# A change to a kernel

A Trainium2 kernel in raw Bass. Each change is traced through the code before it is run; then its result is given, and at the end why.

## The inputs

From the reference program:

~~~python
D_MODEL = 1024
BATCH = 1
SEQ = 128
DEPTH = 1
DEC_BATCH = 1
DEC_SEQ = 512
PAST_LEN = 128
GRID_W = 64
CHUNK = 128
EPS = 1e-6
N_MOD = 6
N_BRANCH = 2
SSD_HEADS = 16
SSD_HEAD_DIM = 64
SSD_WIDTH = SSD_HEADS * SSD_HEAD_DIM
SSD_STATE = 128
SSD_GROUPS = 4
CONV_K = 3
CONV_CH = SSD_WIDTH + 2 * SSD_GROUPS * SSD_STATE
MLSTM_HEADS = 4
MLSTM_HEAD_DIM = 256
MLSTM_WIDTH = MLSTM_HEADS * MLSTM_HEAD_DIM
PEER_HEADS = 8
PEER_KEY_DIM = 256
PEER_N_KEYS = 128
PEER_TOPK = 16
PEER_EXPERTS = PEER_N_KEYS * PEER_N_KEYS
PEER_BLOCK = 128
IN_SPLITS = (SSD_WIDTH, CONV_CH, 2 * SSD_HEADS, MLSTM_WIDTH, MLSTM_WIDTH, MLSTM_WIDTH, MLSTM_WIDTH, 4 * MLSTM_HEADS, N_BRANCH * D_MODEL)
IN_COLS = SSD_WIDTH + CONV_CH + 2 * SSD_HEADS + 4 * MLSTM_WIDTH + 4 * MLSTM_HEADS + N_BRANCH * D_MODEL
kernel_name = 'bidir_ssd_mlstm_peer_prefix_step'
~~~

The reference program's inputs, by name, type and shape:

~~~text
x_prompt: float32 [1, 128, 1024]
x_sample: float32 [1, 512, 1024]
c: float32 [1, 1024]
state_ssd: float32 [1, 1, 2, 16, 64, 128]
state_mlstm_c: float32 [1, 1, 2, 4, 256, 256]
state_mlstm_n: float32 [1, 1, 2, 4, 256]
state_mlstm_m: float32 [1, 1, 2, 4]
c_ctx: float32 [1024]
w_mod: float32 [1, 1024, 6144]
b_mod: float32 [1, 6144]
g_mix_pre: float32 [1, 1024]
g_mix_post: float32 [1, 1024]
g_ffn_pre: float32 [1, 1024]
g_ffn_post: float32 [1, 1024]
w_in: float32 [1, 1024, 9264]
conv_w: float32 [1, 3, 2048]
conv_b: float32 [1, 2048]
ssd_a_log: float32 [1, 2, 16]
ssd_dt_bias: float32 [1, 2, 16]
ssd_d: float32 [1, 2, 16]
ssd_norm_g: float32 [1, 1024]
w_ssd_out: float32 [1, 1024, 1024]
mlstm_i_bias: float32 [1, 2, 4]
mlstm_f_bias: float32 [1, 2, 4]
mlstm_norm_g: float32 [1, 1024]
w_mlstm_out: float32 [1, 1024, 1024]
w_out: float32 [1, 1024, 1024]
peer_w_q: float32 [1, 1024, 2048]
peer_keys1: float32 [1, 128, 128]
peer_keys2: float32 [1, 128, 128]
peer_u: float32 [1, 16384, 1024]
peer_v: float32 [1, 16384, 1024]
~~~

## The kernel

This version passes the check below. Parts that the changes do not touch are left out, as marked.

~~~python
from contextlib import ExitStack
import concourse.bass as bass
from concourse import mybir
P = 128
D = 1024
KT = D // P
BLOCKS = 5
CHUNKS = BLOCKS - 1
TOK = BLOCKS * P
LAT = CHUNKS * P
GRID_W = 64
EPS = 1e-6
HS, PS, NG = 16, 64, 4
HM, DM = 4, 256
CE = DM + 1
HP, TOPK = 8, 16
# ... lines 17 to 21 left out
F32 = mybir.dt.float32
# ... lines 23 to 26 left out
G_N = 232
R_ALOG, R_DTB, R_SKIP, R_IB, R_FB, R_M0 = 0, 32, 64, 96, 104, 112
R_N = 120
# ... lines 30 to 35 stand in the diff
def semaphores(nc, ctx, prefix=""):
    taken = []
    def sem(name):
        taken.append(nc.alloc_semaphore(prefix + name))
        return taken[-1]
    def give_back():
        nc.clear_and_free_semaphores(taken)
        nc.all_engine_barrier()
    ctx.callback(give_back)
    return sem
def row(ap):
    return ap.rearrange("o p f -> p (o f)")
CONSTANTS = 11
def constants(nc, t, ready):
# ... lines 50 to 57 left out
    nc.gpsimd.affine_select(out=t["ident"][:, :], in_=t["ones"][:, :], pattern=[[-1, P]], compare_op=ALU.is_equal,
                            fill=0.0, base=0, channel_multiplier=1).then_inc(ready, 1)
    nc.gpsimd.tensor_copy(t["iota"][:, :], t["iota_i"][:, :]).then_inc(ready, 1)
    pool.wait_ge(ready, 6)
    nc.gpsimd.tensor_scalar(t["maskF"][:, :], t["triF"][:, :], 1.0, -NEG, ALU.subtract, ALU.mult).then_inc(ready, 1)
    nc.gpsimd.tensor_scalar(t["maskB"][:, :], t["triB"][:, :], 1.0, -NEG, ALU.subtract, ALU.mult).then_inc(ready, 1)
# ... lines 64 to 87 stand in the diff
        @block.gpsimd
        def _(pool):
            constants(nc, t, const_ready)
# ... lines 91 to 106 stand in the diff
            nc.scalar.activation(sig[:, :, :], cv[:, :, :], ACT.Sigmoid).then_inc(sig_ready, 1)
            for b in range(BLOCKS):
                act.wait_ge(x_in[b], 16)
                nc.scalar.activation(sq[:, :], x[:, b, :], ACT.Square, accum_out=ss[:, b:b + 1])
                act.drain()
            act.sem_inc(sums_ready, 1)
            act.wait_ge(ms_ready, 1)
            nc.scalar.activation(root[:, :], ss[:, :], ACT.Sqrt).then_inc(root_ready, 1)
            for n in range(2 * BLOCKS):
# ... lines 116 to 126 stand in the diff
        @block.tensor
        def _(pe):
# ... lines 129 to 138 stand in the diff
            pe.wait_ge(const_ready, CONSTANTS)
            for n in range(2 * BLOCKS):
                b, half = n // 2, n % 2
                pe.wait_ge(scaled, b + 1)
                if n >= 4:
                    pe.wait_ge(moved, n - 3)
                for i in range(4):
# ... lines 146 to 172 stand in the diff
            nc.vector.reciprocal(rstd[:, :], root[:, :])
            dve.drain()
# ... lines 175 to 184 stand in the diff
def gate_scalars(nc, t, sb, sem, bank):
    NS, NM = 2 * HS, 2 * HM
    W = NS + NM
    raw, nabs, y, u, lnu = [sb("gt_" + n, [P, BLOCKS, W]) for n in ("raw", "nabs", "y", "u", "lnu")]
    a, fb = sb("gt_a", [P, NS]), sb("gt_fb", [P, NM])
    sums, rest = sb("gt_sums", [P, BLOCKS, NS]), sb("gt_rest", [P, BLOCKS, NS])
    at = lambda start, n: bank[:, start:start + BLOCKS * n].rearrange("p (b n) -> p b n", n=n)
    ps, pt, pm = at(0, NS), at(BLOCKS * NS, NS), (at(2 * BLOCKS * NS, NM), at(2 * BLOCKS * NS + BLOCKS * NM, NM))
    args_ready, exps_ready, ones_added, logs_ready, steps_ready, sums_ready, lists_ready, done = (
        sem("gt_args"), sem("gt_exps"), sem("gt_ones"), sem("gt_logs"), sem("gt_steps"), sem("gt_sums_ready"), sem("gt_lists"), sem("gt_done"))
    G, sm, rows = t["gates"], t["small"], t["rows"]
# ... lines 196 to 198 left out
    def dve_steps():
# ... lines 200 to 208 left out
        nc.vector.tensor_tensor(nabs[:, :, :], u[:, :, :], raw[:, :, :], ALU.min).then_inc(args_ready, 1)
# ... lines 210 to 233 left out
        dve.sem_inc(steps_ready, 1)
# ... lines 235 to 247 left out
        last = nc.tensor.matmul(pm[1], t["ones"][:, :], G[:, :, G_LF:G_LF + NM], start=True, stop=True)
        last.then_inc(sums_ready, 1)
    def dve_lists():
# ... lines 251 to 259 left out
        dve.sem_inc(lists_ready, 1)
# ... lines 261 to 269 left out
        nc.vector.tensor_tensor(G[:, :, G_WD:G_WD + NS], G[:, :, G_WD:G_WD + NS], G[:, :, G_DT:G_DT + NS], ALU.mult)
    return (dve_steps, dve_lists, dve_weights), (act_steps, act_exponentials), (pe_sums, pe_bank_read)
STREAM = [("big", c) for c in (10, 11, 12, 13, 14, 15, 16, 17, 2, 3)]
# ... lines 273 to 287 stand in the diff
        sc = {"xbcT": sb("s_turned", [P, 16, P]), "L": sb("s_L", [P, 2, 2, 4, P]), "Bt": sb("s_Bt", [P, NG, P]),
              "y": sb("s_y", [P, D]), "hm": sb("s_hm", [P, HM, DM]), "v": sb("s_v", [P, HM, CE])}
# ... lines 290 to 296 left out
        sc["Pc"], sc["PcT"] = [s4[:, i * 512:(i + 1) * 512].rearrange("p (h s) -> p h s", h=HM) for i in range(2)]
        sc.update(small_scan_tiles(sb))
# ... lines 299 to 306 stand in the diff
        big_out = [sem("big_out0"), sem("big_out1")]
        mpar_in, row_ready, row_out = sem("mpar_in"), sem("row_ready"), sem("row_out")
        (dve_steps, dve_lists, dve_weights), (act_steps, act_exponentials), (pe_sums, pe_bank_read) = gate_scalars(
            nc, t, sb, sem, S)
        chunks = [("prompt", 0)] + [("back", b) for b in range(CHUNKS, 1, -1)]
        (sp_scan, sp_scan_end, _, _), pe_scan, act_scan, (dve_scan_init, dve_scan), _ = scan_steps(
            nc, dr, t, sem, sc, A, B, S, chunks, (A[:, 0:512], A[:, 512:1024], S))
        block = ctx.enter_context(nc.Block())
        units = []
        for at, (kind, c) in enumerate(LATER):
            units += [(at, kind, c, b) for b in range(BLOCKS if kind == "big" else 1)]
        end_of = [max(k for k, unit in enumerate(units) if unit[0] == at) + 1 for at in range(len(LATER))]
# ... lines 319 to 331 left out
        def _(sp):
            def load(n):
# ... lines 334 to 338 left out
                elif n >= 10:
                    sp.wait_ge(unit_mm, end_of[n - 10])
                sp.dma_start(w[:, n % 2], dr["w_big"][c] if kind == "big" else dr["w_mod"][MOD_FIRST + c]).then_inc(w_in[n % 2], 16)
            def unit(k):
                at = units[k][0]
                if k == 0 or units[k - 1][0] != at:
                    if at:
                        load(X_CH + Q_CH + at + 1) if X_CH + Q_CH + at + 1 < len(STREAM) else None
                if units[k][1] == "mod":
                    modulation(units[k][2])
            def modulation(i):
                v, half = i // 2, (i % 2) * 512
# ... lines 351 to 354 left out
                sp.dma_start(mpar[:, 0, :], dr["b_mod"][:, 2 * D + i * 512:2 * D + (i + 1) * 512].partition_broadcast(2)).then_inc(mpar_in, 16)
                gain = (1, 1, 2, 3)[v] * D + half
# ... lines 357 to 365 stand in the diff
                if j == 0 and s in (0, 13, 20):
                    for buffer in big_out:
# ... lines 368 to 375 left out
        def _(pool):
            for n in range(X_CH + Q_CH):
                if n < X_CH:
                    pool.wait_ge(x_act, 4 * n + 4)
                    to = dr["xbcT"]
                else:
                    pool.wait_ge(q_tile_free, 4 * (n - X_CH) + 4)
                    to = dr["qkT"]
                for b in range(BLOCKS):
                    pool.dma_start(to[b][:, 4 * (n % 4):4 * (n % 4) + 4, :], big[:, n % 2, :].rearrange("p (m t) -> p m t", t=TOK)[:, :, b * P:(b + 1) * P]
                                   ).then_inc(big_out[n % 2], 16)
            for n, (kind, c) in enumerate(u for u in LATER if u[0] == "big"):
                pool.wait_ge(token_moved, BLOCKS * (n + 1))
                pool.dma_start(dr["proj"].rearrange("b p n -> p b n")[:, :, c * 512:(c + 1) * 512],
                               big[:, n % 2, :].rearrange("p (b n) -> p b n", n=512)).then_inc(big_out[n % 2], 16)
            for j in range(2):
                pool.wait_ge(big_out[j], 16 * (BLOCKS * (X_CH + Q_CH) + COLS_T // 512) // 2)
# ... lines 393 to 403 stand in the diff
                    pe.wait_ge(w_in[j], 16 * (at // 2) + 16)
                for k in range(KT):
                    nc.tensor.matmul(pst[m][:, 0:LAT], w[:, j, k, m * P:(m + 1) * P], hT[:, k, P:TOK], start=(k == 0), stop=(k == KT - 1))
                for k in range(KT):
                    last = nc.tensor.matmul(pst[m][:, LAT:TOK], w[:, j, k, m * P:(m + 1) * P], hT[:, k, 0:P], start=(k == 0), stop=(k == KT - 1))
# ... lines 409 to 418 stand in the diff
                else:
                    pe.wait_ge(q_tile_free, n - 3)
                channel_tile(n, X_CH + n // 4, q_mm)
            def unit(k):
                at, kind, c, b = units[k]
                n = X_CH + Q_CH + at
                if k < 3:
                    pe.wait_ge(q_tile_free, 4 * Q_CH - 1 if k == 0 else 4 * Q_CH)
                else:
                    pe.wait_ge(unit_free, k - 2)
# ... lines 429 to 449 stand in the diff
                to = big[:, j, m * TOK:(m + 1) * TOK]
                if m == 0 and n >= 8:
                    act.wait_ge(big_out[j], 16 * BLOCKS * (n // 8))
                act.wait_ge(acc_ready, n + 1)
                nc.scalar.activation(to[:, P:TOK], acc[:, n % 2, 0:LAT], ACT.Silu)
                nc.scalar.activation(to[:, 0:P], acc[:, n % 2, LAT:TOK], ACT.Silu).then_inc(x_act, 1)
            for n in range(4 * Q_CH):
                j, m = (n // 4) % 2, n % 4
                to = big[:, j, m * TOK:(m + 1) * TOK]
                if m == 0:
                    act.wait_ge(big_out[j], 16 * BLOCKS * (X_CH // 2 + n // 8))
                act.wait_ge(q_mm, n + 1)
                nc.scalar.copy(to[:, P:TOK], pst[m][:, 0:LAT])
                nc.scalar.copy(to[:, 0:P], pst[m][:, LAT:TOK]).then_inc(q_tile_free, 1)
            def token_result(k):
                at, kind, c, b = units[k]
# ... lines 466 to 468 left out
                if b == 0:
                    act.wait_ge(big_out[n % 2], 16 * (BLOCKS * (X_CH + Q_CH) // 2 + n // 2))
                act.wait_ge(unit_mm, k + 1)
                nc.scalar.copy(big[:, n % 2, b * 512:(b + 1) * 512], unit_bank[k % 3])
                act.drain()
                act.sem_inc(token_moved, 1)
                in_order(k)
            def in_order(k):
                if k:
                    act.wait_ge(unit_free, k)
                act.sem_inc(unit_free, 1)
# ... lines 480 to 487 left out
        def _(dve):
            dve.wait_ge(small_moved, 1)
            dve_steps()
            dve.wait_ge(par_in, 32)
            for n in range(4 * X_CH):
# ... lines 493 to 497 left out
                pro = acc[:, n % 2, LAT:TOK]
                tap = lambda i: cw[:, i, n:n + 1]
                nc.vector.tensor_scalar(acc[:, n % 2, :], pst[m][:, 0:TOK], tap(1), tap(3), ALU.mult, ALU.add)
# ... lines 501 to 504 left out
                nc.vector.scalar_tensor_tensor(pro[:, 1:], pst[m][:, LAT:TOK - 1], tap(0), pro[:, 1:], ALU.mult, ALU.add)
                dve.drain()
                nc.vector.scalar_tensor_tensor(grid[:, :, 0:GRID_W - 1], u[:, :, 1:], tap(2), grid[:, :, 0:GRID_W - 1], ALU.mult, ALU.add)
                nc.vector.scalar_tensor_tensor(pro[:, 0:P - 1], pst[m][:, LAT + 1:TOK], tap(2), pro[:, 0:P - 1],
                                               ALU.mult, ALU.add).then_inc(acc_ready, 1)
# ... lines 510 to 522 stand in the diff
                if v != V_SHIFT_F:
                    nc.vector.scalar_tensor_tensor(mpar[:, 0, :], mpar[:, 0, :], 1.0 if v == V_SCALE_F else 0.0, mpar[:, 1, :], ALU.add, ALU.mult)
                    dve.drain()
                dve.sem_inc(row_ready, 1)
            def in_order(k):
                dve.wait_ge(unit_free, k)
                dve.sem_inc(unit_free, 1)
            def unit(k):
                if k == 0:
                    dve_lists()
# ... lines 533 to 540 stand in the diff
def scan_steps(nc, dr, t, sem, w, A, B, S, chunks, mstate_banks, preloaded=False):
    N = len(chunks)
    kinds = [kind for kind, _ in chunks]
# ... lines 544 to 547 left out
    units = [2 * HM * (2 if kind == "prompt" else 1) for kind in kinds]
    first_unit = [sum(units[:j]) for j in range(N)]
    tri_mask, mask = (t["maskF_16"], t["maskB_16"]), (t["maskB"], t["maskF"])
    ident = t["ident"]
    dve, act, pe, sp = nc.vector, nc.scalar, nc.tensor, nc.sync
# ... lines 553 to 557 left out
    half = (B[:, 0:512], B[:, 512:1024])
    own = lambda name: sem("s_" + name)
# ... lines 560 to 574 left out
        kind, b = chunks[j]
# ... lines 576 to 586 left out
        kind, b, full, prior, dirs, steps = of(j)
# ... lines 588 to 647 left out
        kind, b, full, prior, dirs, steps = of(j)
# ... lines 649 to 776 left out
    def act_step(j, s, region_free=None):
        kind, b, full, prior, dirs, steps = of(j)
        g = t["gates"][:, b, :]
        if s == 1:
# ... lines 781 to 785 left out
            nc.scalar.copy(xs[:, :], A[:, :]).then_inc(xs_ready, 1)
            act.wait_ge(B_turned, j + 1)
            nc.scalar.copy(Bt[:, :, :].rearrange("p q n -> p (q n)"), S[:, :]).then_inc(B_ready, 1)
        elif full and s in (3, 5, 7, 9):
# ... lines 790 to 798 left out
        elif s == 17:
# ... lines 800 to 804 left out
            nc.scalar.copy(Kt[:, :, :].rearrange("p h c -> p (h c)"), A[:, :]).then_inc(K_ready, 1)
# ... lines 806 to 813 left out
        elif s == 23 and full:
            act.wait_ge(P_turned, j + 1)
            nc.scalar.copy(PcT[:, :, :].rearrange("p h s -> p (h s)"), S[:, :]).then_inc(PT_ready, 1)
    def dve_init():
# ... lines 818 to 824 left out
        dve.sem_inc(init_ready, 1)
    def dve_step(j, s, region_free=None):
        kind, b, full, prior, dirs, steps = of(j)
# ... lines 828 to 837 left out
        elif s == 2:
# ... lines 839 to 843 left out
            dve.sem_inc(xw_ready, 1)
        elif full and s in (4, 6, 8, 10):
# ... lines 846 to 862 left out
        elif full and s == 12:
# ... lines 864 to 867 left out
            if prior:
                dve.wait_ge(yoff_mm[0], j + 1)
                c = G_EA
                nc.vector.tensor_tensor(per_head(yt[:, :]), per_head(B[:, :]), bc_last(g[:, c:c + HS], PS), ALU.mult).then_inc(yoff_used[0], 1)
            else:
                dve.sem_inc(y_done, 1)
# ... lines 874 to 876 left out
        elif s == 14:
            if kind == "sample":
# ... lines 879 to 881 left out
                nc.vector.tensor_tensor(per_head(yt[:, :]), per_head(A[:, :]), bc_last(g[:, c:c + HS], PS), ALU.mult).then_inc(yoff_used[1], 1)
# ... lines 883 to 889 left out
        elif s == 15:
# ... lines 891 to 897 left out
            if kind == "sample":
                nc.vector.tensor_tensor(y[:, :], y[:, :], yt[:, :], ALU.add)
                dve.drain()
                dve.sem_inc(y_done, 1)
        elif s == 16 and kind == "sample":
# ... lines 903 to 906 left out
            dve.sem_inc(norms_ready, 1)
        elif s == 17:
# ... lines 909 to 917 left out
            dve.sem_inc(E_used, 1)
# ... lines 919 to 921 left out
        elif s == 18:
# ... lines 923 to 939 left out
            dve.sem_inc(args_ready, 1)
        elif s == 20:
# ... lines 942 to 946 left out
            dve.sem_inc(Ks_ready, 1)
# ... lines 948 to 955 left out
        elif full and s == 21:
# ... lines 957 to 975 left out
            dve.sem_inc(P_mixed, 1)
        elif kind == "sample" and s == 22:
# ... lines 978 to 981 left out
            dve.sem_inc(inter_used[0], 1)
        elif kind == "sample" and s == 24:
# ... lines 984 to 987 left out
            dve.sem_inc(inter_used[1], 1)
# ... lines 989 to 995 left out
        last = 25 + (units[j] + 2) // 3
        if 26 <= s <= last:
# ... lines 998 to 1007 left out
            if s == last:
                dve.drain()
                dve.sem_inc(chunk_done, 1)
# ... lines 1011 to 1017 left out
def small_scan_tiles(sb):
    tiles = {n: sb("s_" + n, [P, 2, HM]) for n in ("emax", "me", "mx", "nmx", "mn", "rs", "den", "r", "rw", "mp")}
# ... lines 1020 to 1023 left out
RING, GROUPS = 8, 8
# ... lines 1025 to 1027 left out
PIECES = ((0, 0, 0), (0, 0, 1), (1, 0, 0), (1, 0, 1), (0, 1, 0), (0, 1, 1), (1, 1, 0), (1, 1, 1), (2, 0, 0), (2, 1, 0), (2, 0, 1), (2, 1, 1))
def experts(nc, dr, t):
    with ExitStack() as ctx:
        sb = lambda n, s, d=F32: ctx.enter_context(nc.sbuf_tensor("e_" + n, s, d))
        sem = semaphores(nc, ctx, "e_")
# ... lines 1033 to 1037 left out
        S, S2 = sb("S", [P, 2, P]), sb("S2", [P, 2, P])
# ... lines 1039 to 1041 left out
        pick, pickf = sb("pick", [P, 2, TOPK], U32), sb("pickf", [P, 2, TOPK])
# ... lines 1043 to 1068 left out
        bankA = ctx.enter_context(nc.psum_tensor("e_A", [P, D], F32))
        bankB = ctx.enter_context(nc.psum_tensor("e_B", [P, D], F32))
        bankS = ctx.enter_context(nc.psum_tensor("e_spare", [P, 512], F32))
        const_ready, keys_in, w_in = sem("const_ready"), sem("keys_in"), sem("w_in")
# ... lines 1073 to 1075 left out
        in_slot, slot_free = [sem(f"in_slot{j}") for j in range(RING)], sem("slot_free")
        dots_ready, diag_ready = sem("dots_ready"), sem("diag_ready")
        f_mm, acc_free, ss_ready, ms_ready, root_ready, y_ready, y_out, x1_in, row_in = (
            sem("f_mm"), sem("acc_free"), sem("ss_ready"), sem("ms_ready"), sem("root_ready"), sem("y_ready"), sem("y_out"),
            sem("x1_in"), sem("row_in"))
        branches_in, gates_in, shift_in, x_in, piece_in, piece_mm = (
            sem("branches_in"), sem("gates_in"), sem("shift_in"), sem("x_in"), [sem("piece_in0"), sem("piece_in1")], sem("piece_mm"))
        branch_tanh, y_gated, branch_sums, branch_ms, branch_root, branch_rr, scaled, hn_ready = (
            sem("branch_tanh"), sem("y_gated"), sem("branch_sums"), sem("branch_ms"), sem("branch_root"), sem("branch_rr"),
            sem("scaled"), sem("hn_ready"))
        yn_turned, hn_turned, yT_ready, hT_ready, gates_tanh, mixed, mix_turned, mixT_ready = (
            sem("yn_turned"), sem("hn_turned"), sem("yT_ready"), sem("hT_ready"), sem("gates_tanh"), sem("mixed"),
            sem("mix_turned"), sem("mixT_ready"))
        out_sums, out_ms, out_root, x1_ready, x1_sums, x1_ms, x1_root, h2_ready, x1_out = (
            sem("out_sums"), sem("out_ms"), sem("out_root"), sem("x1_ready"), sem("x1_sums"), sem("x1_ms"), sem("x1_root"),
            sem("h2_ready"), sem("x1_out"))
        (sp_scan, sp_scan_end, load_x, load_qk), pe_scan, act_scan, (dve_scan_init, dve_scan), (chunk_done, P_mixed, Ks_ready, hm_done, yoff_last) = scan_steps(
            nc, dr, t, sem, sc, bankA, bankB, bankS[:, :], [("sample", b) for b in range(1, BLOCKS)],
# ... lines 1094 to 1097 left out
        def interleave(scan, merge, prepare, body, finish, body_first=False):
# ... lines 1099 to 1102 left out
            for m in range(-2, HEADS):
                for n in range(GROUPS):
                    at = (m + 2) * GROUPS + n
# ... lines 1106 to 1119 left out
        def _(sp):
            def mod_row(b, v):
                return dr["mod_rows"][min(b, 1):min(b, 1) + 1, v * D:(v + 1) * D].partition_broadcast(P)
            def piece(p, i):
                n, c, part = PIECES[i]
# ... lines 1125 to 1127 left out
                sp.dma_start(wb[:, i % 2, :, :], dr["w_out3"][n][c][part]).then_inc(piece_in[i % 2], 16)
# ... lines 1129 to 1189 left out
            sp.dma_start(w_head[:, :, :], dr["w_q"][HP - 1]).then_inc(w_in, 16)
# ... lines 1191 to 1203 left out
        def _(act):
            def scan(j, s):
                act_scan(j, s, lambda: act.wait_ge(h2_ready, j + 1))
            def merge(p, x):
# ... lines 1208 to 1213 left out
                elif x == 27:
# ... lines 1215 to 1222 left out
                    act.sem_inc(branch_sums, 1)
# ... lines 1224 to 1235 left out
                elif x in (42, 49):
                    c = (x - 42) // 7
                    act.wait_ge(mix_turned, 2 * p + c + 1)
                    nc.scalar.copy(T8[:, c * 512:(c + 1) * 512], bankA[:, c * 512:(c + 1) * 512]).then_inc(mixT_ready, 1)
                elif x == 54:
# ... lines 1241 to 1243 left out
                    act.sem_inc(out_sums, 1)
# ... lines 1245 to 1247 left out
                elif x == 58:
# ... lines 1249 to 1251 left out
                    act.sem_inc(x1_sums, 1)
# ... lines 1253 to 1255 left out
            def prepare(p, part):
                act.wait_ge(h2_turned, 2 * p + part + 1)
                nc.scalar.copy(flat(h2T[:, 4 * part:4 * part + 4, :]), qs[:, :]).then_inc(h2T_half, 1)
            def block_sum(p):
# ... lines 1260 to 1262 left out
                nc.scalar.copy(f[:, :], acc[:, :]).then_inc(acc_free, 1)
            def squares(p):
# ... lines 1265 to 1267 left out
                act.sem_inc(ss_ready, 1)
# ... lines 1269 to 1284 left out
            def body(m, n):
# ... lines 1286 to 1293 left out
                if c < HEADS and n == 1:
                    act.wait_ge(q_mm, c + 1)
                    nc.scalar.copy(flat(qT[:, :, :]), qs[:, 0:2 * P]).then_inc(q_moved, 1)
                    if c + 1 < HEADS:
                        act.dma_start(w_head[:, :, :], dr["w_q"][c % HP]).then_inc(w_in, 16)
                elif c < HEADS and n == 3:
# ... lines 1300 to 1302 left out
                    nc.scalar.copy(flat(S[:, :, :]), qs[:, 0:2 * P]).then_inc(S_moved, 1)
# ... lines 1304 to 1312 left out
            act.wait_ge(const_ready, 1)
            interleave(scan, merge, prepare, body, finish)
        @block.tensor
        def _(pe):
            ident = t["ident"]
            z512 = zero[:, :].unsqueeze(1).to_broadcast([P, 4, P])
            def product(p, i):
                n, c, part = PIECES[i]
                src = (T[5], T[6], T8)[n]
                to = (bankA, bankB, bankB)[n][:, c * 512:(c + 1) * 512]
# ... lines 1323 to 1359 left out
            def prepare(p, part):
# ... lines 1361 to 1366 left out
                for k in range(4):
                    at = (4 * part + k) * P
# ... lines 1369 to 1387 left out
            def body(m, n):
                c = m + 2
                if c < HEADS:
                    if n == 0:
                        pe.wait_ge(w_in, 16 * c + 16)
# ... lines 1393 to 1416 left out
            pe.wait_ge(const_ready, 1)
            interleave(scan, merge, prepare, body, finish)
        @block.vector
        def _(dve):
# ... lines 1421 to 1424 left out
            def merge(p, x):
# ... lines 1426 to 1430 left out
                elif x == 28:
# ... lines 1432 to 1435 left out
                    dve.sem_inc(branch_ms, 1)
# ... lines 1437 to 1442 left out
                elif x == 33:
                    dve.wait_ge(yn_turned, p + 1)
                    nc.vector.tensor_tensor(T[5][:, :].rearrange("p (k t) -> p k t", t=P), bankA[:, :].rearrange("p (k t) -> p k t", t=P),
                                            bc_last(t["gains"][:, 4, :], P), ALU.mult).then_inc(yT_ready, 1)
                elif x == 34:
                    dve.wait_ge(hn_turned, p + 1)
                    nc.vector.tensor_tensor(T[6][:, :].rearrange("p (k t) -> p k t", t=P), bankB[:, :].rearrange("p (k t) -> p k t", t=P),
                                            bc_last(t["gains"][:, 5, :], P), ALU.mult).then_inc(hT_ready, 1)
# ... lines 1451 to 1459 left out
                elif x == 55:
# ... lines 1461 to 1463 left out
                    dve.sem_inc(out_ms, 1)
# ... lines 1465 to 1472 left out
                elif x == 59:
# ... lines 1474 to 1476 left out
                    dve.sem_inc(x1_ms, 1)
# ... lines 1478 to 1487 left out
            def dot_pair(m, n):
# ... lines 1489 to 1497 left out
                dve.sem_inc(dots_ready, 1)
            def choose(c, n):
# ... lines 1500 to 1508 left out
                elif n == 3:
# ... lines 1510 to 1513 left out
                    dve.sem_inc(scored, 1)
# ... lines 1515 to 1540 left out
            def number_of(c, n):
# ... lines 1542 to 1548 left out
                elif n == 1:
# ... lines 1550 to 1561 left out
                    dve.sem_inc(chosen, 1)
# ... lines 1563 to 1594 left out
            nc.vector.memset(zero[:, :], 0.0).then_inc(const_ready, 1)
            interleave(scan, merge, prepare, body, finish, body_first=True)
def programme(nc, dr):
    with ExitStack() as ctx:
        sb = lambda n, s, d=F32: ctx.enter_context(nc.sbuf_tensor(n, s, d))
        t = {n: sb(n, [P, P]) for n in ("ones", "triF", "triB", "ident", "nident", "maskF", "maskB")}
        t.update({n: sb(n, [P, P], BF16) for n in ("ident_16", "maskF_16", "maskB_16")})
# ... lines 1602 to 1611 stand in the diff
    return np.concatenate(a, axis=axis)
def tiles(w, n=512):
    import numpy as np
    rows, columns = w.shape
    return np.ascontiguousarray(w.reshape(rows // P, P, columns // n, n).transpose(2, 1, 0, 3))
def cols(v):
    import numpy as np
    v = v.reshape(*v.shape[:-1], v.shape[-1] // P, P)
    return np.ascontiguousarray(np.moveaxis(v, -1, 0))
def layout(i):
    import numpy as np
    w = i["w_in"][0]
    z, xbc, dt, q, k, v, o, g, m = np.split(w, np.cumsum([1024, 2048, 32, 1024, 1024, 1024, 1024, 16]), axis=1)
# ... lines 1625 to 1638 stand in the diff
    out["keysT"] = np.ascontiguousarray(np.stack([i["peer_keys1"][0].T, i["peer_keys2"][0].T], axis=1))
    out["peer_uv"] = cat(i["peer_u"][0], i["peer_v"][0])
    out["state_ssd"] = np.ascontiguousarray(i["state_ssd"].reshape(2, 1024, 128).transpose(0, 2, 1))
    c = cat(i["state_mlstm_c"].reshape(2, 4, 2, 128, 256), i["state_mlstm_n"].reshape(2, 4, 2, 128, 1))
    out["state_c"] = np.ascontiguousarray(c.transpose(0, 3, 1, 2, 4)).reshape(2, 128, 8 * 257)
# ... lines 1644 to 1655 left out
    arrays, dr = {}, {}
    for name, a in layout({k: np.asarray(v) for k, v in inputs.items()}).items():
        arrays["in_" + name] = np.ascontiguousarray(a)
        dr[name] = nc.dram_tensor("in_" + name, a.shape, F32, kind="ExternalInput").ap()
    for name, shape in SCRATCH.items():
        dr[name] = nc.dram_tensor("scratch_" + name, shape, F32, kind="Internal").ap()
    for name, shape in OUTPUTS.items():
        dr[name] = nc.dram_tensor(name, shape, F32, kind="ExternalOutput").ap()
# ... lines 1664 to 1670 left out
~~~

## The check

Each version is built for the chip and then run in the instruction-level simulator with its race detector on. The run must end, and the outputs must be finite and agree with the reference within bounds. A version can fail by a data race, a semaphore race, a deadlock, NaN or inf, wrong values, a read of memory that it has not written, or a refusal by the build. The simulator fills memory that was never written with NaN and refuses most reads of bytes that still belong to an earlier tile.

## Change 1, to the kernel above

~~~diff
--- before.py
+++ after.py
@@ -30,6 +30,7 @@
 V_SHIFT_A, V_SCALE_A = range(2)
 V_GATE_A, V_SHIFT_F, V_SCALE_F, V_GATE_F, V_ROWS = range(5)
 MOD_FIRST, MOD_LATER = 2 * D // 512, V_ROWS * D // 512
+MOD_M, MOD_ROWS, SMALL_M = 32, 96, 64
 def bc_last(ap, n):
     shape = list(ap.shape) + [n]
     return ap.unsqueeze(len(ap.shape)).to_broadcast(shape)
@@ -64,24 +65,29 @@
     pool.wait_ge(ready, 8)
     for name in ("ident", "maskF", "maskB"):
         nc.gpsimd.tensor_copy(t[name + "_16"][:, :], t[name][:, :]).then_inc(ready, 1)
-def modulate_and_normalise(nc, dr, t, hT):
+def row_parts(nc, to, cv, w):
+    for k in range(KT):
+        g = k % 3
+        last = nc.tensor.matmul(to[MOD_M * g:MOD_M * (g + 1), :], cv[:, k, :], w[:, k, :], start=(k < 3), stop=(k >= KT - 3))
+    return last
+def modulate_and_normalise(nc, dr, t, hT, ahead):
     with ExitStack() as ctx:
         sb = lambda n, s, d=F32: ctx.enter_context(nc.sbuf_tensor(n, s, d))
         sem = semaphores(nc, ctx)
-        cv, sig = t["cv"], sb("cv_sig", [P, KT, 2])
+        cv, sig = t["cv"], sb("cv_sig", [P, KT, MOD_M])
         wm = sb("wm", [P, MOD_FIRST, KT, 512])
-        bias, gain = sb("mod_bias", [2, 2 * D]), sb("mod_gain", [2, D])
-        raw, vec = sb("mod_raw", [2, 2, 512]), sb("mod_vec", [2, 2, D])
+        bias = sb("mod_bias", [P, 2, KT])
+        parts = sb("mod_parts", [MOD_ROWS, 2, 512])
         cols = sb("mod_cols", [P, 2, KT, 2])
         x, sq = sb("x", [P, BLOCKS, D]), sb("x_sq", [P, D])
         ss, root, rstd = sb("x_ss", [P, BLOCKS]), sb("x_root", [P, BLOCKS]), sb("x_rstd", [P, BLOCKS])
-        row_ps = [ctx.enter_context(nc.psum_tensor(f"mod_ps{i}", [2, 512], F32)) for i in range(2)]
+        row_ps = [ctx.enter_context(nc.psum_tensor(f"mod_ps{i}", [MOD_ROWS, 512], F32)) for i in range(2)]
         col_ps = ctx.enter_context(nc.psum_tensor("mod_cols_ps", [P, 2, KT, 2], F32))
         ps = [ctx.enter_context(nc.psum_tensor(f"turn{i}", [P, 4, P], F32)) for i in range(4)]
         small_in, w_in, x_in = sem("small_in"), [sem(f"mod_w{i}") for i in range(MOD_FIRST)], [sem(f"x_in{b}") for b in range(BLOCKS)]
-        sig_ready, silu_ready, chunk_mm, chunk_out, vec_ready = sem("sig_ready"), sem("silu_ready"), sem("chunk_mm"), sem("chunk_out"), sem("vec_ready")
+        sig_ready, silu_ready, chunk_mm, part_ready, picks_ready = sem("sig_ready"), sem("silu_ready"), sem("chunk_mm"), sem("part_ready"), sem("picks_ready")
         const_ready = sem("const_ready")
-        cols_turned, cols_ready, later_in = sem("cols_turned"), sem("cols_ready"), sem("later_in")
+        cols_summed, cols_ready, later_in = sem("cols_summed"), sem("cols_ready"), sem("later_in")
         sums_ready, ms_ready, root_ready, scaled, turned, moved = (
             sem("sums_ready"), sem("ms_ready"), sem("root_ready"), sem("x_scaled"), sem("x_turned"), sem("h_moved"))
         block = ctx.enter_context(nc.Block())
@@ -91,16 +97,19 @@
         @block.sync
         def _(sp):
             sp.dma_start(cv[:, :, :], dr["cvT"]).then_inc(small_in, 16)
-            sp.dma_start(bias[:, :], dr["b_mod"][:, 0:2 * D].partition_broadcast(2)).then_inc(small_in, 16)
-            sp.dma_start(gain[:, :], dr["gain_rows"][:, 0:D].partition_broadcast(2)).then_inc(small_in, 16)
+            sp.dma_start(bias[:, :, :], dr["b_cols"]).then_inc(small_in, 16)
+            sp.dma_start(t["gains"][:, :, :], dr["gains"]).then_inc(small_in, 16)
             sp.dma_start(wm[:, 0], dr["w_mod"][0]).then_inc(w_in[0], 16)
             for b in range(BLOCKS):
                 sp.dma_start(x[:, b, :], dr["x"][b]).then_inc(x_in[b], 16)
             for n in range(1, MOD_FIRST):
                 sp.dma_start(wm[:, n], dr["w_mod"][n]).then_inc(w_in[n], 16)
-            sp.dma_start(t["gains"][:, :, :], dr["gains"]).then_inc(later_in, 16)
             sp.dma_start(t["rows"][:, :], dr["small_rows"].partition_broadcast(P)).then_inc(later_in, 16)
-            sp.wait_ge(later_in, 32)
+            sp.dma_start(ahead["ws"][:, :, :], dr["w_small"]).then_inc(ahead["par_in"], 16)
+            sp.dma_start(ahead["cw"][:, :, :], dr["convT"]).then_inc(ahead["par_in"], 16)
+            for n in range(2):
+                sp.dma_start(ahead["w"][:, n], dr["w_big"][STREAM[n][1]]).then_inc(ahead["w_in"][n], 16)
+            sp.wait_ge(later_in, 16)
         @block.scalar
         def _(act):
             act.wait_ge(small_in, 48)
@@ -116,11 +125,8 @@
                 b, half = n // 2, n % 2
                 act.wait_ge(turned, n + 1)
                 nc.scalar.copy(hT[:, 4 * half:4 * half + 4, b * P:(b + 1) * P], ps[n % 4][:, :, :]).then_inc(moved, 1)
-            act.wait_ge(cols_turned, 1)
-            nc.scalar.copy(cols[:, :, :, :], col_ps[:, :, :, :])
-            act.drain()
-            act.sem_inc(cols_ready, 1)
-            for k in range(KT // 2):
+            act.wait_ge(cols_ready, 1)
+            for k in range(3):
                 for c, tokens in enumerate((slice(0, P), slice(P, TOK))):
                     nc.scalar.activation(hT[:, k, tokens], hT[:, k, tokens], ACT.Identity,
                                          scale=cols[:, V_SCALE_A, k, c:c + 1], bias=cols[:, V_SHIFT_A, k, c:c + 1])
@@ -129,10 +135,15 @@
             def chunk(n):
                 pe.wait_ge(w_in[n], 16)
                 if n >= 2:
-                    pe.wait_ge(chunk_out, n - 1)
-                for k in range(KT):
-                    last = nc.tensor.matmul(row_ps[n % 2][:, :], cv[:, k, :], wm[:, n, k, :], start=(k == 0), stop=(k == KT - 1))
-                last.then_inc(chunk_mm, 1)
+                    pe.wait_ge(part_ready, n - 1)
+                row_parts(nc, row_ps[n % 2], cv, wm[:, n]).then_inc(chunk_mm, 1)
+            def columns(n):
+                v, half = n // 2, 4 * (n % 2)
+                pe.wait_ge(part_ready, n + 1)
+                for i in range(4):
+                    last = nc.tensor.matmul(col_ps[:, v, half + i, :], parts[:, n % 2, i * P:(i + 1) * P], t["pick"][0:MOD_ROWS, 48:50],
+                                            start=True, stop=True)
+                last.then_inc(cols_summed, 1)
             pe.wait_ge(silu_ready, 1)
             for n in range(MOD_FIRST // 2):
                 chunk(n)
@@ -146,27 +157,29 @@
                     k = 4 * half + i
                     last = nc.tensor.transpose(ps[n % 4][:, i, :], x[:, b, k * P:(k + 1) * P], t["ident"][:, :])
                 last.then_inc(turned, 1)
+            pe.wait_ge(picks_ready, 1)
+            for n in range(MOD_FIRST // 2):
+                columns(n)
             for n in range(MOD_FIRST // 2, MOD_FIRST):
                 chunk(n)
-            pe.wait_ge(vec_ready, MOD_FIRST)
-            for v in (V_SCALE_A, V_SHIFT_A):
-                for k in range(KT):
-                    last = nc.tensor.transpose(col_ps[:, v, k, :], vec[:, v, k * P:(k + 1) * P], t["ident"][0:2, 0:2])
-            last.then_inc(cols_turned, 1)
+            for n in range(MOD_FIRST // 2, MOD_FIRST):
+                columns(n)
         @block.vector
         def _(dve):
             dve.wait_ge(sig_ready, 1)
             nc.vector.tensor_tensor(cv[:, :, :], cv[:, :, :], sig[:, :, :], ALU.mult).then_inc(silu_ready, 1)
-            def vector(n):
-                v, w = n // 2, slice((n % 2) * 512, (n % 2) * 512 + 512)
+            def part(n):
                 dve.wait_ge(chunk_mm, n + 1)
-                nc.vector.tensor_tensor(raw[:, n % 2, :], row_ps[n % 2][:, :], bias[:, n * 512:(n + 1) * 512], ALU.add).then_inc(chunk_out, 1)
-                dve.drain()
-                if v == V_SHIFT_A:
-                    nc.vector.tensor_copy(vec[:, v, w], raw[:, n % 2, :]).then_inc(vec_ready, 1)
-                else:
-                    nc.vector.scalar_tensor_tensor(vec[:, v, w], raw[:, n % 2, :], 1.0, gain[:, w], ALU.add, ALU.mult).then_inc(vec_ready, 1)
-            vector(0)
+                if n >= 2:
+                    dve.wait_ge(cols_summed, n - 1)
+                nc.vector.tensor_copy(parts[:, n % 2, :], row_ps[n % 2][:, :]).then_inc(part_ready, 1)
+            dve.wait_ge(const_ready, CONSTANTS)
+            nc.vector.tensor_tensor(t["pick"][:, 0:48], t["ident"][:, 0:48], t["ident"][:, 64:112], ALU.add)
+            dve.drain()
+            nc.vector.tensor_tensor(t["pick"][:, 48:50], t["ident"][:, 32:34], t["pick"][:, 0:2], ALU.add)
+            dve.drain()
+            dve.sem_inc(picks_ready, 1)
+            part(0)
             dve.wait_ge(sums_ready, 1)
             nc.vector.tensor_scalar(ss[:, :], ss[:, :], 1.0 / D, EPS, ALU.mult, ALU.add).then_inc(ms_ready, 1)
             dve.wait_ge(root_ready, 1)
@@ -175,10 +188,16 @@
             for b in range(BLOCKS):
                 nc.vector.tensor_scalar(x[:, b, :], x[:, b, :], rstd[:, b:b + 1], None, ALU.mult).then_inc(scaled, 1)
             for n in range(1, MOD_FIRST):
-                vector(n)
-            dve.wait_ge(cols_ready, 1)
+                part(n)
+            dve.wait_ge(cols_summed, MOD_FIRST)
+            nc.vector.tensor_tensor(cols[:, :, :, :], col_ps[:, :, :, :], bc_last(bias[:, :, :], 2), ALU.add)
+            dve.drain()
+            nc.vector.scalar_tensor_tensor(cols[:, V_SCALE_A, :, :], cols[:, V_SCALE_A, :, :], 1.0, bc_last(t["gains"][:, 0, :], 2),
+                                           ALU.add, ALU.mult)
+            dve.drain()
+            dve.sem_inc(cols_ready, 1)
             dve.wait_ge(moved, 2 * BLOCKS)
-            for k in range(KT // 2, KT):
+            for k in range(3, KT):
                 for c, tokens in enumerate((slice(0, P), slice(P, TOK))):
                     nc.vector.tensor_scalar(hT[:, k, tokens], hT[:, k, tokens], cols[:, V_SCALE_A, k, c:c + 1],
                                             cols[:, V_SHIFT_A, k, c:c + 1], ALU.mult, ALU.add)
@@ -273,15 +292,15 @@
 for _i, _c in enumerate((0, 1, 4, 5, 6, 7, 8, 9)):
     STREAM += [("big", _c), ("mod", _i)]
 MODULATIONS = MOD_LATER
-def project_and_scan(nc, dr, t, hT):
+def project_and_scan(nc, dr, t, hT, ahead):
     X_CH, Q_CH = 4, 4
     LATER = STREAM[X_CH + Q_CH:]
     with ExitStack() as ctx:
         sb = lambda n, s, d=F32: ctx.enter_context(nc.sbuf_tensor(n, s, d))
         sem = semaphores(nc, ctx)
-        w = sb("w_chunk", [P, 2, KT, 512])
-        ws = sb("w_small", [P, KT, 48])
-        cw = sb("conv_par", [P, 4, 16])
+        w, ws, cw = ahead["w"], ahead["ws"], ahead["cw"]
+        smallT = sb("small_turned", [P, TOK])
+        parts = sb("row_parts", [MOD_ROWS, 512])
         acc = sb("conv_acc", [P, 2, TOK])
         big = sb("tile_out", [P, 2, 4 * TOK])
         mpar = sb("mod_par", [2, 2, 512])
@@ -299,8 +318,9 @@
         pst = [ctx.enter_context(nc.psum_tensor(f"pj{i}", [P, 1024], F32)) for i in range(4)]
         A, B, S = pst[0], pst[1], pst[2][:, 0:512]
         unit_bank = [pst[2][:, 512:1024], pst[3][:, 0:512], pst[3][:, 512:1024]]
-        w_in = [sem("w_in0"), sem("w_in1")]
-        par_in, small_mm, small_moved = sem("par_in"), sem("small_mm"), sem("small_moved")
+        w_in, par_in = ahead["w_in"], ahead["par_in"]
+        small_parts, small_out, small_mm, small_moved = sem("small_parts"), sem("small_out"), sem("small_mm"), sem("small_moved")
+        part_ready, row_mm = sem("row_part_ready"), sem("row_mm")
         x_mm, q_mm, x_tile_free, q_tile_free = sem("x_mm"), sem("q_mm"), sem("x_tile_free"), sem("q_tile_free")
         acc_ready, x_act, unit_mm, unit_free, token_moved, sums_free = (
             sem("acc_ready"), sem("x_act"), sem("unit_mm"), sem("unit_free"), sem("token_moved"), sem("sums_free"))
@@ -357,9 +377,7 @@
                 sp.dma_start(mpar[:, 1, :], dr["gain_rows"][:, gain:gain + 512].partition_broadcast(2)).then_inc(mpar_in, 16)
             def store_row(i):
                 sp.dma_start(dr["mod_rows"][:, i * 512:(i + 1) * 512], mpar[:, 0, :]).then_inc(row_out, 16)
-            sp.dma_start(ws[:, :, :], dr["w_small"]).then_inc(par_in, 16)
-            sp.dma_start(cw[:, :, :], dr["convT"]).then_inc(par_in, 16)
-            for n in range(X_CH + Q_CH + 1):
+            for n in range(2, X_CH + Q_CH + 1):
                 load(n)
             load(X_CH + Q_CH + 1)
             def scan(j, s):
@@ -393,11 +411,16 @@
         @block.tensor
         def _(pe):
             pe.wait_ge(par_in, 32)
-            for b in range(BLOCKS):
+            for bank, tokens in ((unit_bank[0], slice(0, 512)), (unit_bank[1][:, 0:P], slice(512, TOK))):
                 for k in range(KT):
-                    last = nc.tensor.matmul(unit_bank[0][:, b * 48:(b + 1) * 48], hT[:, k, b * P:(b + 1) * P], ws[:, k, :],
-                                            start=(k == 0), stop=(k == KT - 1))
-            last.then_inc(small_mm, 1)
+                    g = SMALL_M * (k % 2)
+                    last = nc.tensor.matmul(bank[g:g + SMALL_M, :], ws[:, k, :], hT[:, k, tokens], start=(k < 2), stop=(k >= KT - 2))
+                last.then_inc(small_parts, 1)
+            def small_columns():
+                pe.wait_ge(small_out, 2)
+                for b in range(BLOCKS):
+                    last = nc.tensor.matmul(unit_bank[2][:, b * 48:(b + 1) * 48], smallT[:, b * P:(b + 1) * P], t["pick"][:, 0:48], start=True, stop=True)
+                last.then_inc(small_mm, 1)
             def channel_tile(n, at, done):
                 j, m = (n // 4) % 2, n % 4
                 if m == 0:
@@ -409,10 +432,14 @@
                 last.then_inc(done, 1)
             for n in range(4 * X_CH):
                 if n == 2:
+                    pe.wait_ge(small_out, 2)
+                elif n == 3:
                     pe.wait_ge(small_moved, 1)
                 if n >= 4:
                     pe.wait_ge(x_tile_free, n - 3)
                 channel_tile(n, n // 4, x_mm)
+                if n == 0:
+                    small_columns()
             for n in range(4 * Q_CH):
                 if n < 4:
                     pe.wait_ge(x_tile_free, 4 * X_CH - 3 + n)
@@ -429,21 +456,31 @@
                 if b == 0:
                     pe.wait_ge(w_in[n % 2], 16 * (n // 2) + 16)
                 to = unit_bank[k % 3]
-                for k8 in range(KT):
-                    if kind == "big":
+                if kind == "big":
+                    for k8 in range(KT):
                         last = nc.tensor.matmul(to, hT[:, k8, b * P:(b + 1) * P], w[:, n % 2, k8, :], start=(k8 == 0), stop=(k8 == KT - 1))
-                    else:
-                        last = nc.tensor.matmul(to[0:2, :], t["cv"][:, k8, :], w[:, n % 2, k8, :], start=(k8 == 0), stop=(k8 == KT - 1))
+                else:
+                    last = row_parts(nc, to, t["cv"], w[:, n % 2])
                 last.then_inc(unit_mm, 1)
+                if k and units[k - 1][1] == "mod":
+                    row_sum(k - 1)
                 if k == 0:
                     pe.wait_ge(q_tile_free, 4 * Q_CH)
                     pe_sums()
                     pe_bank_read()
+            def row_sum(k):
+                pe.wait_ge(part_ready, units[k][2] + 1)
+                nc.tensor.matmul(unit_bank[k % 3][0:2, :], t["pick"][0:MOD_ROWS, 48:50], parts[:, :], start=True, stop=True).then_inc(row_mm, 1)
             weave(unit, pe_scan)
+            row_sum(len(units) - 1)
         @block.scalar
         def _(act):
+            act.wait_ge(small_parts, 1)
+            nc.scalar.copy(smallT[:, 0:512], unit_bank[0]).then_inc(small_out, 1)
+            act.wait_ge(small_parts, 2)
+            nc.scalar.copy(smallT[:, 512:TOK], unit_bank[1][:, 0:P]).then_inc(small_out, 1)
             act.wait_ge(small_mm, 1)
-            nc.scalar.copy(t["small"][:, :, :].rearrange("p b n -> p (b n)"), unit_bank[0][:, 0:48 * BLOCKS]).then_inc(small_moved, 1)
+            nc.scalar.copy(t["small"][:, :, :].rearrange("p b n -> p (b n)"), unit_bank[2][:, 0:48 * BLOCKS]).then_inc(small_moved, 1)
             act_steps()
             for n in range(4 * X_CH):
                 j, m = (n // 4) % 2, n % 4
@@ -510,13 +547,21 @@
                 dve.wait_ge(acc_ready, n + 1)
                 dve.sem_inc(x_tile_free, 1)
             dve_scan_init()
+            def mod_part(k):
+                at, kind, i, b = units[k]
+                if kind != "mod":
+                    return
+                dve.wait_ge(unit_mm, k + 1)
+                if i:
+                    dve.wait_ge(row_mm, i)
+                nc.vector.tensor_copy(parts[:, :], unit_bank[k % 3][0:MOD_ROWS, :]).then_inc(part_ready, 1)
             def mod_result(k):
                 at, kind, i, b = units[k]
                 if kind != "mod":
                     return
                 v = i // 2
                 dve.wait_ge(mpar_in, 32 * i + 32)
-                dve.wait_ge(unit_mm, k + 1)
+                dve.wait_ge(row_mm, i + 1)
                 nc.vector.tensor_tensor(mpar[:, 0, :], unit_bank[k % 3][0:2, :], mpar[:, 0, :], ALU.add)
                 dve.drain()
                 in_order(k)
@@ -533,8 +578,11 @@
                     dve_weights()
                     dve.drain()
                 else:
-                    mod_result(k - 1)
+                    mod_part(k - 1)
+                    if k >= 2:
+                        mod_result(k - 2)
             weave(unit, dve_scan)
+            mod_part(len(units) - 1)
             mod_result(len(units) - 1)
 FULL_STEPS = 32
 BACK_STEPS = (0, 1, 2, 13, 14, 15, 16, 17, 18, 19, 20, 25, 26, 27, 28, 29)
@@ -1602,10 +1650,15 @@
         t["iota_i"], t["iota"] = sb("iota_i", [P, TOPK], mybir.dt.int32), sb("iota", [P, TOPK])
         t["rows"], t["skip"], t["gains"] = sb("rows", [P, R_N]), sb("skip", [P, HS]), sb("gains", [P, 6, KT])
         t["small"], t["gates"] = sb("small", [P, BLOCKS, 48]), sb("gates", [P, BLOCKS, G_N])
-        t["cv"] = sb("cv", [P, KT, 2])
-        with nc.sbuf_tensor("hT", [P, KT, TOK], F32) as hT:
-            modulate_and_normalise(nc, dr, t, hT)
-            project_and_scan(nc, dr, t, hT)
+        t["cv"], t["pick"] = sb("cv", [P, KT, MOD_M]), sb("pick", [P, 50])
+        with ExitStack() as first:
+            held = lambda n, s: first.enter_context(nc.sbuf_tensor(n, s, F32))
+            sem = semaphores(nc, first, "ahead_")
+            hT = held("hT", [P, KT, TOK])
+            ahead = {"w": held("w_chunk", [P, 2, KT, 512]), "ws": held("w_small", [P, KT, SMALL_M]), "cw": held("conv_par", [P, 4, 16]),
+                     "w_in": [sem("w_in0"), sem("w_in1")], "par_in": sem("par_in")}
+            modulate_and_normalise(nc, dr, t, hT, ahead)
+            project_and_scan(nc, dr, t, hT, ahead)
         experts(nc, dr, t)
 def cat(*a, axis=-1):
     import numpy as np
@@ -1625,14 +1678,15 @@
     g = g.reshape(1024, 2, 2, 4).transpose(0, 2, 1, 3).reshape(1024, 16)
     out = {}
     out["x"] = cat(i["x_prompt"].reshape(1, 128, 1024), i["x_sample"].reshape(4, 128, 1024), axis=0)
-    out["cvT"] = np.ascontiguousarray(np.moveaxis(cols(cat(i["c_ctx"][None], i["c"], axis=0)), 1, 2))
+    out["cvT"] = cat(np.moveaxis(cols(cat(i["c_ctx"][None], i["c"], axis=0)), 1, 2), np.zeros((P, KT, MOD_M - 2), np.float32))
     out["w_mod"] = tiles(i["w_mod"][0])
     out["b_mod"] = i["b_mod"]
+    out["b_cols"] = cols(i["b_mod"][0, :2 * D].reshape(2, D))
     out["gain_rows"] = cat(*[i[n] for n in ("g_mix_pre", "g_mix_post", "g_ffn_pre", "g_ffn_post")])
     out["gains"] = cols(np.stack([i[n][0] for n in ("g_mix_pre", "g_mix_post", "g_ffn_pre", "g_ffn_post", "ssd_norm_g", "mlstm_norm_g")]))
     out["small_rows"] = cat(*[i[n].reshape(1, -1) for n in ("ssd_a_log", "ssd_dt_bias", "ssd_d", "mlstm_i_bias", "mlstm_f_bias", "state_mlstm_m")])
     out["w_big"] = tiles(cat(z, v, o, m, xbc, q, k))
-    out["w_small"] = tiles(cat(dt, g), 48)[0]
+    out["w_small"] = tiles(cat(dt, g, np.zeros((D, SMALL_M - 48), np.float32)), SMALL_M)[0]
     out["convT"] = cols(cat(i["conv_w"][0], i["conv_b"], axis=0))
     out["w_out3"] = np.stack([tiles(i[n][0]).reshape(2, P, 2, 4, 512).transpose(0, 2, 1, 3, 4) for n in ("w_ssd_out", "w_mlstm_out", "w_out")])
     out["w_q"] = tiles(cat(i["peer_w_q"][0][:, 256:], i["peer_w_q"][0][:, :256]), 256)
~~~

### Trace

1. The hunks in order.
   - Constants `MOD_M`=32, `MOD_ROWS`=96, `SMALL_M`=64.
   - `row_parts` spreads 8 matmuls over three 32-row output groups. `modulate_and_normalise` gains `ahead`, and `bias`, `parts`, `row_ps` and the semaphores change.
   - SP: gains move under `small_in`; the `ws`, `cw` and first two `w` loads move into this block; `later_in` goes to 16.
   - ACT: the `col_ps` copy, its drain and its increment are removed; the affine covers k 0..2.
   - PE: `columns(n)` replaces the transposes. DVE: builds `pick`, runs `part(n)`, builds `cols`, affine k 3..7.
   - `project_and_scan`: `smallT`, `parts`, `small_columns`, `row_sum`, `mod_part`, and `mod_result` one unit later.
   - `programme` and `layout`: an outer stack, "ahead_" semaphores, padded `cvT` and `w_small`, and `b_cols`.

2. `row_parts`: g=0 takes k=0,3,6; g=1 takes 1,4,7; g=2 takes 2,5. `start=(k < 3)` marks each group's first matmul and `stop=(k >= KT - 3)` its last. Could one start clear another group's bits in the same bank? The Trainium skill's PSUM page says the clear covers the bank times the written 32-partition quadrants. Groups at rows 0, 32 and 64 with M=32 are separate quadrants, so the sums stand.

3. `pick`: columns 0..47 are 1 at p=j and p=64+j. Columns 48..49 add `ident[:, 32:34]`, giving 1 at j, 32+j and 64+j. DVE waits `const_ready` 11 first, drains between the two writes, and drains before `sem_inc(picks_ready, 1)`. With `pick[0:MOD_ROWS, 48:50]`, `columns` sums exactly the three groups' rows 0 and 1.

4. First block's rotation. PE runs chunk 0, chunk 1, the transposes, columns 0 and 1 (`part_ready` 1, 2), chunk 2 (`part_ready` 1), chunk 3 (2), columns 2 and 3 (3, 4). DVE part 2 waits `cols_summed` 1 before reusing slot 0, and part 3 waits 2. Part 1 follows the scaling, which needs only `sums_ready` and `root_ready` from ACT. No cycle appears, and each slot has its wait.

5. Values. `b_cols` is [128,2,8], and `bc_last` makes it [128,2,8,2], matching `col_ps`. One input is PSUM and one SBUF. The scale row becomes (c+1)*gain with gain index 0, `g_mix_pre`, as before. ACT waits `small_in` 48, now cv, bias and gains; DVE inherits that through `sig_ready`. Padded `cv` columns are 0 and stay 0 after the product with sig.

6. ACT tail. What ordered the hT copies before the affine that reads them? The removed lines were `act.wait_ge(cols_turned, 1)`, the copy, `act.drain()` and `act.sem_inc(cols_ready, 1)`. That drain came after the ten `nc.scalar.copy(hT[...], ps[n % 4]...)` instructions. Now `act.wait_ge(cols_ready, 1)` is followed directly by `nc.scalar.activation(hT[:, k, tokens], hT[:, k, tokens], ...)` on the same engine.

7. Does `cols_ready` carry the copies' completion? DVE increments it before `dve.wait_ge(moved, 2 * BLOCKS)`, so that wait does not count. DVE reaches it through `cols_summed` 4 from PE. PE's only knowledge of `moved` is `pe.wait_ge(moved, n - 3)`, and its last trip, n=9, waits for 6. Copies n=0..5 are therefore ordered before the affine. Copies n=6 (block 3, half 0) and n=8 (block 4, half 0) write `hT[:, 0:4, 384:512]` and `[512:640]`. The affine at k=0, tokens 128..639 reads and overwrites those bytes, and nothing waits for them.

8. Does same-queue order on ACT suffice? FIFO issue is not completion. The Trainium skill's VectorE page measures stale same-engine read-after-write without a semaphore, including a ScalarE accumulator output used as the next scale. It does not give the plain ScalarE copy case. The kernel itself treats ACT this way: `act.drain()` follows each Square, even where the next trip only rewrites `sq`. DVE waits on its own `acc_ready` before `sem_inc(x_tile_free, 1)`. In time the copies probably land well before chunks 2 and 3 finish, but no edge says so.

9. Small projection. Groups at rows 0 and 64 with M=64 have separate starts (`k < 2`). ACT copies `unit_bank[0]` and `[1]` after `small_parts` 1 and 2; `small_columns` waits `small_out` 2 and writes `unit_bank[2]`. Channel tile 2 uses pst[2] after `small_out` 2, and tile 3 uses pst[3] after `small_moved`. Tiles 0 and 1 touch neither. `smallT` is fully written, all 128 rows and 640 columns.

10. Row sums. DVE `mod_part(k-1)` waits `unit_mm` k and, past the first, `row_mm` i before rewriting `parts`. PE `row_sum(k-1)` waits `part_ready` i+1, then writes rows 0..1 of the same bank. `mod_result` waits `row_mm` i+1. PE unit k waits `unit_free` k-2, whose mod unit k-3 is freed in DVE unit k-1, after PE unit k-2 issued its sum. For the last unit, 57, the calls after `weave` close it on both engines. The weave body and ACT's unit function are left out, so the positions against the scan steps cannot be counted; a deadlock is not shown.

11. Prefetch. `w_in` and `par_in` live in the outer stack, are not cleared at the first block's end, and the second block waits on them: `par_in` 32, and `w_in` 16 for slot 0. `load` starts at 2. In the first block `w`, `ws` and `cw` add about 34 KiB while the old vectors' 24 KiB mostly leave; the largest pieces (wm 64, w 32, hT 20, x 20 KiB) total well below the limit. The second block grows by about 6 KiB; its total cannot be formed.

12. Forecast: arithmetic, shapes and the new rotations hold. The one fault seen is the removed ACT drain, which leaves copies 6 and 8 unordered with the in-place affine on the same hT bytes. This holds on every schedule as a missing edge, so the race detector should report it. The doubt is whether it regards ScalarE's own queue as sufficient order.

Verdict before the run: it fails with a data race (chance of passing: 31 in 100).

### Result

The version failed with a data race.

~~~text
RaceCondition: Single-core race (core 0)
READ(hT) without proper synchronization with prior op WRITE(hT) which is Activation instruction #14, but this READ is only synchronized with Activation instructions through #13.
Prior Instruction I-121 : ACT TensorCopy wait:S[x_turned]>=7 out=[dt.float32@hT_set+384:[[5120, 128], [640, 4], [1, 128]]] in=[dt.float32@turn2_set:[[512, 128], [1, 512]]]  update:S[h_moved]++1
Current Instruction I-130 : ACT Activation out=[dt.float32@hT_set+128:[[5120, 128], [1, 512]]] in=[dt.float32@hT_set+128:[[5120, 128], [1, 512]], dt.float32@mod_cols_set+1:[[32, 128], [1, 1]], dt.float32@mod_cols_set+17:[[32, 128], [1, 1]], 0] func=ActivationFunctionType.Identity 
~~~

## Trying a fix

Step 7 found it: I-121 waits `x_turned` 7, so it is copy n=6, Activation instruction #14; I-130 is the k=0 affine, ordered only through #13, copy n=5. The repair must supply all ten copies' completion; ACT's own wait for `moved` 10 does, as DVE's does.

~~~diff
--- before.py
+++ after.py
@@ -127,4 +127,5 @@
                 nc.scalar.copy(hT[:, 4 * half:4 * half + 4, b * P:(b + 1) * P], ps[n % 4][:, :, :]).then_inc(moved, 1)
             act.wait_ge(cols_ready, 1)
+            act.wait_ge(moved, 2 * BLOCKS)
             for k in range(3):
                 for c, tokens in enumerate((slice(0, P), slice(P, TOK))):
~~~

All ten copies increment `moved` before this point in ACT's program, so the wait can be met and orders every copy before every affine; DVE's half already has the same wait. No space is added and no count changes. The remaining risk is a second fault that this one hid, in the prefetch across the two blocks or in the row sums woven among left-out scan steps. The printed rotations there look complete, so a pass is more likely than not. Chance of passing: 85 in 100.

The patched version passed the check.

The run confirms that the wait for `moved` removes the race and that no second fault shows; it was not run on a chip. It cures the fault and gives up no part of the change. "The repair must supply all ten copies' completion" is too wide: copies n=7 and n=9 write k 4 to 7, which ACT's affine over k 0 to 2 leaves alone, so a count of 9 covers n=8.

## Why change 1 failed

By the message, the checker does not take ACT's queue order as completion: an ACT read of bytes that ACT wrote needs an edge. Before the change, the `act.drain()` after the `col_ps` copy gave it; the Trainium skill's PSUM page says that a drain waits for the engine to go idle. Harm on a chip is unclear: the stale same-engine reads measured on the VectorE page came from neighbouring instructions, while matmuls and DVE work intervene here.

The trace in hindsight. The forecast was right, by the true cause: step 6 found the removed drain and step 7 decided it, and both hold. The failing run settles step 12's doubt, whether the checker accepts ScalarE's own queue as order: it does not. Step 8's "probably land well before" is a guess that no run times. Step 10 left a deadlock open because the weave and unit lines are left out; the patched version's run shows neither a deadlock nor a race there in the simulator.

To carry over. When a change removes a ScalarE or VectorE drain, list the earlier writes on that engine that the drain covered. For each one whose bytes a later instruction touches, check that a semaphore wait or another drain still completes the write before that instruction.
